# A change to a kernel

A Trainium2 kernel in Tile. Each change is traced through the code before it is run; then its result is given, and at the end why.

## The inputs

From the reference program:

~~~python
D_MODEL = 1024
BATCH = 1
SEQ = 1024
DEPTH = 1
GDN_HEADS = 4
GDN_HEAD_DIM = 128
GDN_WIDTH = GDN_HEADS * GDN_HEAD_DIM
CONV_WIDTH = 4
CHUNK = 64
SWA_HEADS = 8
SWA_HEAD_DIM = 64
SWA_WIDTH = SWA_HEADS * SWA_HEAD_DIM
DILATED_PATTERNS = ((128, 1), (512, 4), (2048, 16))
NUM_BUCKETS = 32
MAX_DISTANCE = 2048
MIX_WIDTH = GDN_WIDTH + SWA_WIDTH
IN_SIZES = (GDN_WIDTH, GDN_WIDTH, GDN_WIDTH, GDN_WIDTH, GDN_HEADS, GDN_HEADS,
            SWA_WIDTH, SWA_WIDTH, SWA_WIDTH)
IN_COLS = sum(IN_SIZES)
D_FF = ((-(-8 * D_MODEL // 3)) + 255) // 256 * 256
RMS_EPS = 1e-6
kernel_name = 'hybrid_gdn_dilated_swa_block'
_drawn_inputs = setup_inputs
def setup_inputs(seed: int = 0) -> dict:
    key = jax.random.key(seed)
    ks = jax.random.split(key, 16)
    f32 = jnp.float32
    nrm = lambda k_, shape, scale: jax.random.normal(k_, shape, f32) * scale
    dt = jnp.exp(jax.random.uniform(ks[4], (DEPTH, GDN_HEADS), f32, math.log(1e-3), math.log(1e-1)))
    return {
        'x': nrm(ks[0], (BATCH, SEQ, D_MODEL), 1.0),
        'w_in': nrm(ks[1], (DEPTH, D_MODEL, IN_COLS), D_MODEL ** -0.5),
        'conv_w': nrm(ks[2], (DEPTH, CONV_WIDTH, 3 * GDN_WIDTH), CONV_WIDTH ** -0.5),
        'a_log': jnp.log(jax.random.uniform(ks[3], (DEPTH, GDN_HEADS), f32, 1.0, 16.0)),
        'dt_bias': dt + jnp.log(-jnp.expm1(-dt)),
        'onorm_g': 1.0 + nrm(ks[5], (DEPTH, GDN_HEAD_DIM), 0.1),
        'rel_bias': nrm(ks[6], (NUM_BUCKETS, SWA_HEADS), 0.2),
        'w_out': nrm(ks[7], (DEPTH, MIX_WIDTH, D_MODEL), MIX_WIDTH ** -0.5),
        'g_mix_pre': 1.0 + nrm(ks[8], (DEPTH, D_MODEL), 0.1),
        'g_mix_post': 1.0 + nrm(ks[9], (DEPTH, D_MODEL), 0.1),
        'w_gate': nrm(ks[10], (DEPTH, D_MODEL, D_FF), D_MODEL ** -0.5),
        'w_up': nrm(ks[11], (DEPTH, D_MODEL, D_FF), D_MODEL ** -0.5),
        'w_down': nrm(ks[12], (DEPTH, D_FF, D_MODEL), D_FF ** -0.5),
        'g_ffn_pre': 1.0 + nrm(ks[13], (DEPTH, D_MODEL), 0.1),
        'g_ffn_post': 1.0 + nrm(ks[14], (DEPTH, D_MODEL), 0.1),
    }
def setup_inputs(seed=0):
    import zlib
    import numpy as np
    out = dict(_drawn_inputs(seed))
    spreads = {}
    factors = {}
    for name, (base, spread) in spreads.items():
        noise = np.random.default_rng([zlib.crc32(name.encode()), seed]).standard_normal(out[name].shape)
        drawn = base * np.exp(spread * noise) if base else spread * noise
        out[name] = __import__('jax').numpy.asarray(drawn.astype(out[name].dtype))
    for name, factor in factors.items():
        out[name] = (out[name] * factor).astype(out[name].dtype)
    return out
~~~

## The kernel

This version passes the check below. Parts that the changes do not touch are left out, as marked.

~~~python
import bisect
import math
from contextlib import ExitStack
import numpy as np
import concourse.bass as bass
import concourse.tile as tile
from concourse import mybir
from concourse._compat import with_exitstack
F32 = mybir.dt.float32
F32R = mybir.dt.float32r
BF16 = mybir.dt.bfloat16
AF = mybir.ActivationFunctionType
ALU = mybir.AluOpType
AX = mybir.AxisListType
PSUM = bass.MemoryType.PSUM
DRAM = bass.MemoryType.DRAM
P = 128
S = 1024
D = 1024
NT = S // P
KT = D // P
GH = 4
AH = 8
FF = 2816
NF = FF // P
EPS = 1e-6
GRP = 2
REV = 1152
NEG = -1.0e30
def sub(ap, dims, off=0):
    return bass.AP(tensor=ap.tensor, offset=ap.offset + off, ap=[list(d) for d in dims])
def flip(ap):
    p, (s, n) = [list(d) for d in ap.ap]
    return bass.AP(tensor=ap.tensor, offset=ap.offset + s * (n - 1), ap=[p, [-s, n]])
def _free(ap):
    n = 1
    for d in ap.shape[1:]:
        n *= d
    return n
class Event:
    def __init__(self):
        self.t = None
class Strand:
    def __init__(self, gen, prio, ready):
        self.gen, self.prio, self.ready, self.wait, self.done = gen, prio, ready, None, Event()
class Lane:
    def __init__(self):
        self.busy = []
    def place(self, ready, dur):
        i = bisect.bisect_left(self.busy, (ready, ready))
        if i and self.busy[i - 1][1] > ready:
            ready = self.busy[i - 1][1]
        while i < len(self.busy) and self.busy[i][0] < ready + dur:
            ready = max(ready, self.busy[i][1])
            i += 1
        self.busy.insert(i, (ready, ready + dur))
        if len(self.busy) > 400:
            del self.busy[:100]
        return ready + dur
class Engine:
    def __init__(self, w, real, kind):
        self.w, self.real, self.kind, self.lane = w, real, kind, Lane()
    def __getattr__(self, name):
        fn = getattr(self.real, name)
        def call(*args, **kw):
            r = fn(*args, **kw)
            self.w.note(self, name, args, kw)
            return r
        return call
class Weaver:
    def __init__(self, nc):
        self.T, self.now, self.strands = nc.tensor, 0.0, []
        self.ready, self.used, self.slots = {}, {}, {}
        self.dma, self.sp = Lane(), Lane()
    def note(self, eng, name, args, kw):
# ... lines 76 to 78 left out
        outs = [out] + [kw[k] for k in ("accum_out",) if isinstance(kw.get(k), bass.AP)]
        ins = [x for x in aps if not any(x is o for o in outs)]
        n = max(_free(x) for x in aps)
        psum = any(str(x.tensor.name) in self.psum for x in ins)
        on = [x.tensor.name for x in outs]
        r = max([self.ready.get(x.tensor.name, 0.0) for x in ins] + [self.used.get(o, 0.0) for o in on] + [0.0])
        if name == "dma_start":
            size = 4.0 * _free(out) * out.shape[0]
# ... lines 87 to 89 left out
        else:
            sc = sum(1 for x in ins if _free(x) == 1)
            if eng.kind == "A":
                d = 55 + 0.83 * n + 93 * (len(outs) - 1) + 45 * sc
            elif eng.kind == "G":
                d = 230 + 165.0 * n if ALU.pow in vals else (60 + 0.83 * n if name == "memset" else 140 + 1.7 * n)
            elif name in ("tensor_scalar", "tensor_copy", "memset") and not psum:
                d = 65 + 0.52 * n
            elif name == "reciprocal":
                d = 70 + 8.0 * (n - 1)
            else:
                d = 65 + 1.04 * n + (60 if name == "scalar_tensor_tensor" else 0)
            e = eng.lane.place(r, d)
            t = e + 100.0
        for o in on:
            self.ready[o] = max(self.ready.get(o, 0.0), t)
        for x in ins:
            self.used[x.tensor.name] = max(self.used.get(x.tensor.name, 0.0), e)
        for o in on:
            self.used[o] = max(self.used.get(o, 0.0), e)
    psum = set()
    def take(self, key, bufs, name, is_psum):
        h = self.slots.setdefault(key, [])
        if len(h) >= bufs:
            self.used[name] = self.used.get(h[-bufs], 0.0)
        h.append(name)
        if is_psum:
            self.psum.add(name)
    def free_at(self, pool, tag, bufs=None):
        bufs = bufs or pool.bufs
        h = self.slots.get((pool.name, tag), [])
        return self.used.get(h[-bufs], 0.0) if len(h) >= bufs else 0.0
    def _pe(self, out, ins, cost, first):
        r = max(self.ready.get(x.tensor.name, 0.0) for x in ins)
        if first:
            r = max(r, self.used.get(out.tensor.name, 0.0))
        self.now = max(self.now, r) + cost
        o = out.tensor.name
        self.ready[o] = self.now + 200.0
        self.used[o] = max(self.used.get(o, 0.0), self.now)
        for x in ins:
            self.used[x.tensor.name] = max(self.used.get(x.tensor.name, 0.0), self.now)
    def mm(self, out, lhsT, rhs, start=True, stop=True):
        self.T.matmul(out, lhsT, rhs, start=start, stop=stop)
        n, m = _free(rhs), _free(lhsT)
        self._pe(out, (lhsT, rhs), max(n, 256) * 0.4217 if rhs.dtype == F32R else max(n, m) * 1.667, start)
    def tr(self, out, in_, ident):
        self.T.transpose(out, in_, ident)
        self._pe(out, (in_, ident), 107.0, True)
    def spawn(self, gen, prio):
        s = Strand(gen, prio, self.now)
        self.strands.append(s)
        return s.done
    def time(self, x):
        if isinstance(x, (int, float)):
            return x
        return self.ready.get(x.tensor.name, 0.0)
    def fire(self, ev, *what):
        ev.t = max([self.now] + [self.time(x) for x in what])
    def run(self, *until):
        while not all(e.t is not None for e in until):
            best, nxt = None, None
            for s in self.strands:
                if s.wait is not None:
                    if s.wait.t is None:
                        continue
                    s.ready, s.wait = max(s.ready, s.wait.t), None
                if s.ready <= self.now:
                    if best is None or (s.prio, s.ready) < (best.prio, best.ready):
                        best = s
                elif nxt is None or s.ready < nxt:
                    nxt = s.ready
            if best is None:
                assert nxt is not None, "no strand can go on"
                self.now = nxt
                continue
            try:
                r = next(best.gen)
            except StopIteration:
                self.strands.remove(best)
                best.done.t = self.now
                continue
            best.ready = self.now
            if isinstance(r, Event):
                best.wait = r
            elif isinstance(r, (list, tuple)):
                best.ready = max([self.now] + [self.time(x) for x in r])
            else:
                best.ready += r
class Pool:
    def __init__(self, w, pool, name, bufs, is_psum):
        self.w, self.pool, self.name, self.bufs, self.is_psum = w, pool, name, bufs, is_psum
    def tile(self, shape, dtype, name, tag=None, bufs=None):
        kw = {}
        if tag is not None:
            kw["tag"] = tag
        if bufs is not None:
            kw["bufs"] = bufs
        t = self.pool.tile(shape, dtype, name=name, **kw)
        if tag is not None:
            self.w.take((self.name, tag), bufs or self.bufs, t.tensor.name, self.is_psum)
        return t
@with_exitstack
def block_kernel(ctx: ExitStack, tc: tile.TileContext, a, out):
    nc = tc.nc
    w = Weaver(nc)
    V, A, G, SY = (Engine(w, e, k) for e, k in ((nc.vector, "V"), (nc.scalar, "A"), (nc.gpsimd, "G"), (nc.sync, "S")))
    mm, tr = w.mm, w.tr
    ctx.enter_context(tc.manual_schedule(engines={mybir.EngineType.PE}))
    def split(hi, lo, src, scale=None):
        if scale is None:
            A.copy(hi, src)
            V.tensor_tensor(lo, src, hi.bitcast(F32), ALU.subtract)
        else:
            A.activation(hi, src, AF.Copy, scale=scale)
            V.scalar_tensor_tensor(lo, src, scale, hi.bitcast(F32), ALU.mult, ALU.subtract)
    def mm3(ps, lh, ll, rh, rl, first, last):
        mm(ps, lh, rh, start=first, stop=False)
        mm(ps, lh, rl, start=False, stop=False)
        mm(ps, ll, rh, start=False, stop=last)
    def pool(stack, name, bufs, space=None, side=None):
        kw = {}
        if space is not None:
            kw["space"] = space
        if side is not None:
            kw["side"] = side
        return Pool(w, stack.enter_context(tc.tile_pool(name=name, bufs=bufs, **kw)), name, bufs, space == PSUM)
    pc = pool(ctx, "pc", 1)
    dr = pool(ctx, "dr", 1, space=DRAM)
    ident = pc.tile([P, P], F32, name="ident")
    G.dma_start(ident[:], a["c_ident"])
    mhalf = pc.tile([P, 32], F32, name="mhalf")
    V.memset(mhalf[:], -0.5)
    def rstd_from(pool, ss, scale, eps, tag):
        n = ss.shape[-1]
        m = pool.tile([P, n], F32, name=tag + "_m", tag=tag + "_m")
        V.tensor_scalar(m[:], ss, scale, eps, ALU.mult, ALU.add)
        r = pool.tile([P, n], F32, name=tag + "_r", tag=tag + "_r")
        G.tensor_tensor(r[:], m[:], mhalf[:, :n], ALU.pow)
        return r
    d_kq = dr.tile([NT, P, GH, 4, 64], F32, name="d_kq")
    d_g = dr.tile([NT, P, GH, P], F32, name="d_g")
    d_kd = dr.tile([NT, P, GH, P], F32, name="d_kd")
    d_bv = dr.tile([NT, P, GH, P], F32, name="d_bv")
    d_gt = dr.tile([GH, P, S], F32, name="d_gt")
    d_mix = dr.tile([KT, P, S], F32, name="d_mix")
    d_a = dr.tile([P, 32, 64], F32, name="d_a")
    d_x = dr.tile([P, 32, 32], F32, name="d_x")
    d_xt = dr.tile([P, 32, 32], F32, name="d_xt")
    d_q = dr.tile([2, 512, S], F32, name="d_q")
    d_k = dr.tile([2, 512, S], F32, name="d_k")
    d_v = dr.tile([NT, P, AH, P], F32, name="d_v")
    d_rev = dr.tile([AH, REV], F32, name="d_rev")
    d_x2 = dr.tile([S, D], F32, name="d_x2")
    pg = ctx.enter_context(ExitStack())
    pgv = pool(pg, "pgv", 1)
    gE = pgv.tile([P, 2, 32], F32, name="gE")
    nbeg = pgv.tile([P, 32], F32, name="nbeg")
    egsw = pgv.tile([P, 32], F32, name="egsw")
    rq = pgv.tile([P, GH, NT], F32, name="rq")
    rqsw = pgv.tile([P, 32], F32, name="rqsw")
    rqs2 = pgv.tile([P, 32], F32, name="rqs2")
    onorm = pgv.tile([P, 1], F32, name="onorm")
    sh = ctx.enter_context(ExitStack())
    ph = pool(sh, "ph", 1, side="right")
    hTh = ph.tile([P, KT, S], F32R, name="hTh")
    hTl = ph.tile([P, KT, S], F32R, name="hTl")
    wp = pool(sh, "wp", 2, side="right")
    pj = pool(sh, "pj", 2, space=PSUM, side="right")
    loaded = {}
    def load_w(ci):
        if ci not in loaded:
            wr = wp.tile([P, KT, P], F32, name="wr", tag="wr")
            SY.dma_start(wr[:], a["w_in"][ci])
            wh = wp.tile([P, KT, P], F32R, name="wh", tag="wh")
            wl = wp.tile([P, KT, P], F32R, name="wl", tag="wl")
            split(wh[:], wl[:], wr[:])
            loaded[ci] = (wh, wl)
        return loaded[ci]
    def proj_half(ci, hf, sink):
        wh, wl = load_w(ci)
        yield [wl, w.free_at(pj, "pj")]
        ps = pj.tile([P, 512], F32, name="pj", tag="pj")
        sl = slice(hf * 512, hf * 512 + 512)
        for k in range(KT):
            mm3(ps[:], wh[:, k, :], wl[:, k, :], hTh[:, k, sl], hTl[:, k, sl], k == 0, k == KT - 1)
            if k < KT - 1:
                yield 0
        sink(hf, ps)
    def proj_qk(c0, m):
        dd, scale = (d_q, 0.125) if c0 == 16 else (d_k, None)
        def sink(hf, ps):
            hi = wp.tile([P, 512], F32R, name="bh", tag="bh")
            lo = wp.tile([P, 512], F32R, name="bl", tag="bl")
            split(hi[:], lo[:], flip(ps[:]) if c0 == 16 else ps[:], scale)
            c = (1 - hf if c0 == 16 else hf) * 512
            for i, z in enumerate((hi, lo)):
                SY.dma_start(dd[i, m * P:(m + 1) * P, c:c + 512], z[:].bitcast(F32))
        for hf in range(2):
            yield from proj_half(c0 + m, hf, sink)
    def proj_v(m):
        wc = [load_w(24 + 2 * m + c) for c in range(2)]
        for t in range(NT):
            yield [wc[0][1], wc[1][1], w.free_at(pj, "pj")]
            ps = pj.tile([P, 4, 64], F32, name="pj", tag="pj")
# ... lines 295 to 301 left out
            vs = wp.tile([P, 4, 2, 64], F32R, name="vs", tag="bh")
            split(vs[:, :, 0, :], vs[:, :, 1, :], ps[:])
            SY.dma_start(d_v[t, :, 4 * m:4 * m + 4, :], vs[:].rearrange("p h c d -> p h (c d)").bitcast(F32))
    def gate(h):
        def sink(hf, ps):
            st_ = wp.tile([P, 512], F32, name="gst", tag="bl")
            A.activation(st_[:], ps[:], AF.Silu)
            SY.dma_start(d_gt[h, :, hf * 512:hf * 512 + 512], st_[:])
        for hf in range(2):
            yield from proj_half(12 + h, hf, sink)
# ... lines 312 to 314 left out
    ev_gate = Event()
    s1 = ctx.enter_context(ExitStack())
    pt = pool(s1, "pt", 4, space=PSUM)
    pm = pool(s1, "pm", 2, space=PSUM)
    pl = pool(s1, "pl", 1)
    pk = pool(s1, "pk", 2)
    def const(name, shape, src):
        t = pl.tile(shape, F32, name=name)
        G.dma_start(t[:], src)
        return t
# ... lines 325 to 338 left out
    beta = pl.tile([P, GH, NT], F32, name="beta")
    nbeta = pl.tile([P, GH, NT], F32, name="nbeta")
    edec = pl.tile([P, 32], F32, name="edec")
    g = pl.tile([P, GH, NT], F32, name="g")
    attnT = pl.tile([P, 32, 64], F32, name="attnT")
    ev_g, ev_dec = Event(), Event()
    def beta_alpha():
        wb2 = pl.tile([P, KT, 16], F32R, name="wb2")
        split(wb2[:, :, 0:8], wb2[:, :, 8:16], wba[:])
        ba = pl.tile([16, S], F32, name="ba")
        for hf in range(2):
            ps = pm.tile([P, 512], F32, name="pm", tag="pm")
# ... lines 351 to 356 left out
        bp = pm.tile([P, 512], F32, name="pm", tag="pm")
# ... lines 358 to 360 left out
        eb = pl.tile([P, GH, NT], F32, name="eb")
        A.activation(eb[:], bpv[:, 0:4, :], AF.Exp, scale=-1.0)
        V.tensor_scalar(eb[:], eb[:], 1.0, None, ALU.add)
        V.reciprocal(beta[:], eb[:])
        V.tensor_scalar(nbeta[:], beta[:], -1.0, None, ALU.mult)
        y = pl.tile([P, GH, NT], F32, name="sp_y")
        V.tensor_tensor(y[:], bpv[:, 4:8, :], dtb[:].unsqueeze(2).broadcast_to([P, GH, NT]), ALU.add)
        ny = pl.tile([P, GH, NT], F32, name="sp_ny")
        V.tensor_scalar(ny[:], y[:], -1.0, None, ALU.mult)
        V.tensor_tensor(ny[:], ny[:], y[:], ALU.min)
        A.activation(ny[:], ny[:], AF.Exp)
        V.tensor_scalar(y[:], y[:], 0.0, None, ALU.max)
        den = pl.tile([P, GH, NT], F32, name="sp_den")
        V.tensor_scalar(den[:], ny[:], 2.0, None, ALU.add)
        V.reciprocal(den[:], den[:])
        V.tensor_tensor(ny[:], ny[:], den[:], ALU.mult)
        V.tensor_tensor(den[:], ny[:], ny[:], ALU.mult)
        ser = pl.tile([P, GH, NT], F32, name="sp_ser")
        V.tensor_scalar(ser[:], den[:], 2.0 / 17.0, 2.0 / 15.0, ALU.mult, ALU.add)
        for n in (13, 11, 9, 7, 5, 3, 1):
            V.tensor_tensor(ser[:], ser[:], den[:], ALU.mult)
            V.tensor_scalar(ser[:], ser[:], 2.0 / n, None, ALU.add)
        V.tensor_tensor(ser[:], ser[:], ny[:], ALU.mult)
        V.tensor_tensor(y[:], y[:], ser[:], ALU.add)
        A.activation(alog[:], alog[:], AF.Exp)
        V.scalar_tensor_tensor(g[:], y[:], -1.0, alog[:].unsqueeze(2).broadcast_to([P, GH, NT]), ALU.mult, ALU.mult)
        w.fire(ev_g, g)
        yield [g]
        gf = g[:].rearrange("p h t -> p (h t)")
        gp = pm.tile([P, 512], F32, name="pm", tag="pm")
        for i, m in enumerate((tri[:], trisw[:], tgt[:], halves[:, 0, :], halves[:, 1, :])):
            mm(gp[:, 32 * i:32 * i + 32], m, gf)
        eg = pl.tile([P, 32], F32, name="eg")
# ... lines 394 to 400 left out
        oh = pv.tile([32, REV], F32, name="oh", tag="tmp0")
        G.dma_start(oh[:], a["c_onehot"])
        rv = pv.tile([AH, REV], F32, name="rv", tag="tmp1")
        G.dma_start(rv[:], a["c_lnc"])
        rb = pv.tile([32, AH], F32, name="rb")
        G.dma_start(rb[:], a["rel_bias"])
        yield [rb, oh, rv]
        for j in range(3):
            ps = pm.tile([P, 512], F32, name="pm", tag="pm")
            sl = slice(j * 384, (j + 1) * 384)
            mm(ps[0:AH, 0:384], rb[:], oh[:, sl])
            V.tensor_tensor(rv[:, sl], ps[0:AH, 0:384], rv[:, sl], ALU.add)
            yield [w.free_at(pm, "pm")]
        SY.dma_start(d_rev[:], rv[:])
        w.fire(ev_ba)
    def conv(raw, wi):
        yc = pk.tile([P, S], F32, name="yc", tag="yc", bufs=1)
        V.tensor_scalar(yc[:], raw[:, 0:S], convw[:, wi, 0:1], None, ALU.mult)
        for j in range(1, 4):
            V.scalar_tensor_tensor(yc[:], raw[:, j:j + S], convw[:, wi, j:j + 1], yc[:], ALU.mult, ALU.add)
        return yc
    def tok_major(src, b):
        tp = pt.tile([P, 4, P], F32, name="tp", tag="tp")
        for k in range(4):
            tr(tp[:, k, :], src(4 * b + k), ident[:])
        return tp
    def sumsq(tp, ss):
        sq = pk.tile([P, 4, P], F32, name="sq4", tag="sq4", bufs=1)
        A.activation(sq[:], tp[:], AF.Square)
        V.tensor_reduce(ss, sq[:], AX.X, ALU.add)
    kqs, ev_k, ev_q = {}, [Event() for _ in range(GH)], [Event() for _ in range(GH)]
    def post_k(h, raw):
        yc = conv(raw, 4 + h)
        ys = pk.tile([P, S], F32, name="ys", tag="ys")
        A.activation(ys[:], yc[:], AF.Silu)
        kq = kqs[h] = pk.tile([P, NT, 4, 64], F32, name="kq", tag="kq")
        kn = pk.tile([P, NT, P], F32, name="kn", tag="kn")
        for b in range(2):
            yield [ys, w.free_at(pt, "tp")]
            tp = tok_major(lambda k: ys[:, k * P:(k + 1) * P], b)
            ss = pk.tile([P, 4], F32, name="ssk", tag="ssk")
            sumsq(tp, ss[:])
            rk = rstd_from(pk, ss[:], 1.0, 1e-6, "rk")
            V.tensor_tensor(kn[:, 4 * b:4 * b + 4, :], tp[:], rk[:].unsqueeze(2).broadcast_to([P, 4, P]), ALU.mult)
        for b in range(2):
            yield [kn, w.free_at(pt, "tp")]
# ... lines 447 to 449 left out
        yield ev_dec
        V.tensor_tensor(kn[:], kn[:], edec[:, h * 8:h * 8 + 8].unsqueeze(2).broadcast_to([P, NT, P]), ALU.mult)
        SY.dma_start(d_kd[:, :, h, :].rearrange("t p d -> p t d"), kn[:])
    def post_q(h, raw):
# ... lines 454 to 458 left out
        ssq = pk.tile([P, 8], F32, name="ssq", tag="ssq")
# ... lines 460 to 466 left out
    def intra(h):
        yield ev_g
        dT = []
        for i, (m_in, lhs) in enumerate(((mD, tri), (mDT, tgt))):
            rh = pk.tile([P, NT, 64], F32, name="rhd", tag="rhd")
            G.tensor_tensor(rh[:], g[:, h, :].unsqueeze(2).broadcast_to([P, NT, 64]),
                            m_in[:].unsqueeze(1).broadcast_to([P, NT, 64]), ALU.mult)
            yield [rh, w.free_at(pm, "pm")]
            dp = pm.tile([P, 512], F32, name="pm", tag="pm")
            mm(dp[:], lhs[:], rh[:].rearrange("p t j -> p (t j)"))
            if i == 0:
                dst = pk.tile([P, NT, 64], F32, name="am", tag="am")[:]
            else:
                dst = attnT[:, h * 8:h * 8 + 8, :]
            A.activation(dst, dp[:].rearrange("p (t j) -> p t j", t=NT), AF.Exp)
            G.tensor_tensor(dst, dst, m_in[:].unsqueeze(1).broadcast_to([P, NT, 64]), ALU.mult)
            dT.append(dst)
        V.tensor_tensor(dT[0], dT[0], nbeta[:, h, :].unsqueeze(2).broadcast_to([P, NT, 64]), ALU.mult)
        yield ev_q[h]
        kq = kqs[h]
        for b in range(2):
            yield [w.free_at(pm, "pm")]
            kk = pm.tile([P, 4, 2, 64], F32, name="pm", tag="pm")
# ... lines 490 to 498 left out
    def post_v(h, raw):
        yc = conv(raw, 8 + h)
        ys = pk.tile([P, S], F32, name="ys", tag="ys")
        A.activation(ys[:], yc[:], AF.Silu)
        yield ev_g
        kn = pk.tile([P, NT, P], F32, name="kn", tag="kn")
        for b in range(2):
            yield [ys, w.free_at(pt, "tp")]
            tp = tok_major(lambda k: ys[:, k * P:(k + 1) * P], b)
            V.tensor_tensor(kn[:, 4 * b:4 * b + 4, :], tp[:],
                            beta[:, h, 4 * b:4 * b + 4].unsqueeze(2).broadcast_to([P, 4, P]), ALU.mult)
        SY.dma_start(d_bv[:, :, h, :].rearrange("t p d -> p t d"), kn[:])
    def inverse():
        rp = pm.tile([P, 512], F32, name="pm", tag="pm")
# ... lines 513 to 515 left out
        la = pv.tile([P, 32, 32], F32, name="la", tag="tmp0")
        for cb in range(4):
            SY.dma_start(la[cb * 32:(cb + 1) * 32, :, :],
                         d_a[cb * 32:(cb + 1) * 32, :, (cb % 2) * 32:(cb % 2) * 32 + 32].rearrange("i u j -> u i j"))
        X = pv.tile([P, 32, 32], F32, name="X")
        G.dma_start(X[:], a["c_id32"].partition_broadcast(P))
        for k in range(31):
            n, m = 31 - k, k + 1
            tm = pv.tile([P, 256], F32, name="tm", tag="tm", bufs=2)
            tv = tm[:, 0:n * m].rearrange("p (i j) -> p i j", j=m)
            V.tensor_tensor(tv, la[:, k + 1:, k:k + 1].broadcast_to([P, n, m]),
                            X[:, k:k + 1, 0:m].broadcast_to([P, n, m]), ALU.mult)
            V.tensor_tensor(X[:, k + 1:, 0:m], X[:, k + 1:, 0:m], tv, ALU.add)
        xt = pv.tile([P, 32, 32], F32, name="xtr", tag="tmp1")
        V.tensor_copy(xt[:], X[:].rearrange("p i j -> p j i"))
        SY.dma_start(d_x[:], X[:])
        SY.dma_start(d_xt[:], xt[:])
        B = pv.tile([P, 32, 64], F32, name="B")
        V.memset(B[:], 0.0)
        uz = pv.tile([P, 32, 32], F32, name="uz", tag="tmp1")
        V.memset(uz[:], 0.0)
        a21 = pv.tile([P, 32, 32], F32, name="a21", tag="tmp0")
# ... lines 538 to 540 left out
            SY.dma_start(B[cb * 32:(cb + 1) * 32, :, b * 32:b * 32 + 32],
                         d_x[cb * 32:(cb + 1) * 32].rearrange("u i j -> i u j"))
            if b:
                SY.dma_start(uz[cb * 32:(cb + 1) * 32, :, :],
                             d_xt[cb * 32:(cb + 1) * 32].rearrange("u i j -> i u j"))
        yield [B, uz, a21]
        for q in range(4):
            sl = slice(q * 8, q * 8 + 8)
            yield [w.free_at(pm, "pm")]
            zp = pm.tile([P, 8, 32], F32, name="pm", tag="pm")
            for u in range(8):
                for c in range(2):
                    o = c * 64
                    mm(zp[o:o + 32, u, :], a21[o:o + 64, q * 8 + u, :], uz[o:o + 64, q * 8 + u, :])
            zz = pv.tile([P, 8, 64], F32, name="zz", tag="zz", bufs=2)
# ... lines 556 to 560 left out
            t2 = pm.tile([P, 8, 32], F32, name="pm", tag="pm")
            for u in range(8):
                for c in range(2):
                    o = c * 64
                    mm(t2[o:o + 64, u, :], zz[o:o + 32, u, :], B[o:o + 32, q * 8 + u, 0:32])
            V.tensor_tensor(B[:, sl, 0:32], B[:, sl, 0:32], t2[:], ALU.add)
            yield [B]
            for b in range(2):
                yield [w.free_at(pm, "pm")]
                gg = pm.tile([P, 4, 2, 64], F32, name="pm", tag="pm")
# ... lines 571 to 576 left out
                gs = pv.tile([P, 4, P], F32, name="gs", tag="gs", bufs=2)
# ... lines 578 to 580 left out
    def raw_sink(raw):
        def sink(hf, ps):
            A.copy(raw[:, 3 + hf * 512:3 + hf * 512 + 512], ps[:])
        return sink
    def new_raw():
        raw = pk.tile([P, 3 + S], F32, name="raw", tag="raw")
        V.memset(raw[:, 0:3], 0.0)
        return raw
    done_inv = Event()
    def chained_inverse(evs):
        for e in evs:
            yield e
        yield from inverse()
        w.fire(done_inv)
    def main():
# ... lines 596 to 600 left out
        def chunks(item):
            kind, i = item
            return [24 + 2 * i, 25 + 2 * i] if kind == "bv" else [base[kind] + i]
        def ahead(n):
            if n < len(order):
                for c in chunks(order[n]):
                    load_w(c)
        yield ev_h[0]
        raws = [new_raw(), new_raw()]
        for hf in range(2):
            if hf:
                yield ev_h[1]
            for i, c in enumerate((4, 0)):
                yield from proj_half(c, hf, raw_sink(raws[i]))
        w.spawn(post_k(0, raws[0]), 1)
        w.spawn(beta_alpha(), 2)
        fin = [w.spawn(post_q(0, raws[1]), 1), w.spawn(intra(0), 3)]
        ahead(2)
        for n in range(2, len(order)):
            kind, i = order[n]
            ahead(n)
            if kind in ("k", "q", "v"):
                raw = new_raw()
                for hf in range(2):
                    yield from proj_half(base[kind] + i, hf, raw_sink(raw))
                    if hf == 0:
                        ahead(n + 1)
                if kind == "k":
                    w.spawn(post_k(i, raw), 1)
                elif kind == "q":
                    fin += [w.spawn(post_q(i, raw), 1), w.spawn(intra(i), 3)]
                    if i == GH - 1:
                        w.spawn(chained_inverse(fin), 3)
                else:
                    ev_post.append(w.spawn(post_v(i, raw), 1))
                    if i == GH - 1:
                        w.fire(ev_inv)
            elif kind == "bv":
                yield from proj_v(i)
                w.fire(ev_v[i], d_v)
            elif kind == "gate":
                yield from gate(i)
            else:
                yield from proj_qk(base[kind], i)
                if kind == "bk":
                    w.fire(ev_qk[i], d_q, d_k)
            ahead(n + 1)
        w.fire(ev_gate)
    with ExitStack() as s0:
        px = pool(s0, "px", 3)
        gb = px.tile([P, D], F32, name="gb", bufs=1)
        G.dma_start(gb[:], a["g_mix_pre"].partition_broadcast(P))
        def norm_in():
            for t in range(NT):
                xt = px.tile([P, D], F32, name="xt", tag="xt")
                SY.dma_start(xt[:], a["x"][t * P:(t + 1) * P, :])
                sq = px.tile([P, D], BF16, name="sq", tag="sq", bufs=1)
                ss = px.tile([P, 1], F32, name="ss", tag="ss")
# ... lines 659 to 664 left out
                for b in range(2):
                    yield [w.free_at(pt, "tp")]
                    tp = pt.tile([P, 4, P], F32, name="tp", tag="tp")
# ... lines 668 to 671 left out
                if t % 4 == 3:
                    w.fire(ev_h[t // 4], hTl)
        done_in = w.spawn(norm_in(), 0)
        ev_main = w.spawn(main(), 9)
        w.run(done_in)
    pv = pool(s1, "pv", 1)
    w.fire(ev_pv)
    w.run(ev_inv, done_inv, ev_ba)
    w.run(*ev_post)
    s1.close()
    s2 = ctx.enter_context(ExitStack())
    at = pool(s2, "at", 2)
    sc = s2.enter_context(ExitStack())
    ch = pool(sc, "ch", 2)
    sps = s2.enter_context(ExitStack())
    pa = [[pool(sps, n, 1, space=PSUM)] for n in ("pS", "pT", "pV")]
    scp = ctx.enter_context(ExitStack())
    cp = pool(scp, "cp", 1, space=PSUM)
    def bank(i, shape, name):
        pa[i].append(pa[i].pop(0))
        return pa[i][-1].tile(shape, F32, name=name, tag=name)
    def bank_at(i, name):
        return w.free_at(pa[i][0], name)
    st = ch.tile([P, GH, P], F32, name="state", bufs=1)
    V.memset(st[:], 0.0)
    def chain_load(t):
        kq = ch.tile([P, GH, 4, 64], F32, name="ckq", tag="ckq")
        SY.dma_start(kq[:], d_kq[t])
        gg = ch.tile([P, GH, P], F32, name="cg", tag="cg")
        SY.dma_start(gg[:], d_g[t])
        kd = ch.tile([P, GH, P], F32, name="ckd", tag="ckd")
        SY.dma_start(kd[:], d_kd[t])
        bv = ch.tile([P, GH, P], F32, name="cbv", tag="cbv")
        SY.dma_start(bv[:], d_bv[t])
        return kq, gg, kd, bv
    def chain():
        late = None
        nxt = chain_load(0)
        for t in range(NT):
            kq, gg, kd, bv = nxt
            if t + 1 < NT:
                nxt = chain_load(t + 1)
            o = ch.tile([P, GH, P], F32, name="o", tag="o")
            for c in range(2):
                nat = slice(c * 64, c * 64 + 64)
                sw = slice(64 - c * 64, 128 - c * 64)
                us = [h * 8 + t for h in range(GH)]
                yield [kq, st, w.free_at(cp, "p1")]
                p1 = cp.tile([P, GH, P], F32, name="p1", tag="p1")
                for h in range(GH):
                    mm(p1[:, h, :], kq[:, h, 2 * c:2 * c + 2, :], st[:, h, :])
                R = ch.tile([P, GH, P], F32, name="R", tag="R", bufs=1)
                for h in range(GH):
                    V.scalar_tensor_tensor(R[nat, h, :], p1[nat, h, :], nbeg[nat, us[h]:us[h] + 1], bv[nat, h, :],
                                           ALU.mult, ALU.add)
                G.tensor_tensor(st[:], st[:], gE[:, c, t::8].unsqueeze(2).broadcast_to([P, GH, P]), ALU.mult)
                yield [R, gg, w.free_at(cp, "p2")]
                p2 = cp.tile([P, GH, P], F32, name="p2", tag="p2")
                for h in range(GH):
                    mm(p2[:, h, :], gg[nat, h, :], R[nat, h, :])
                vn = ch.tile([P, GH, P], F32, name="vn", tag="vn", bufs=1)
                A.copy(vn[nat, :, :], p2[nat, :, :])
                for h in range(GH):
                    A.activation(o[sw, h, :], p1[sw, h, :], AF.Copy, scale=egsw[sw, us[h]:us[h] + 1])
                yield [vn, kd, w.free_at(cp, "p3")]
                p3 = cp.tile([P, GH, P], F32, name="p3", tag="p3")
                for h in range(GH):
                    mm(p3[:, h, :], kd[nat, h, :], vn[nat, h, :])
                V.tensor_tensor(st[:], st[:], p3[:], ALU.add)
                V.tensor_tensor(o[sw, :, :], o[sw, :, :], p2[sw, :, :], ALU.add)
                if c == 0 and late is not None:
                    yield [late[1], w.free_at(cp, "p2")]
                    chain_out(*late)
                    late = None
            chain_norm(o, t)
            late = (t, o)
        yield [o]
        chain_out(*late)
    ev_o = [Event() for _ in range(NT)]
    def chain_norm(o, t):
        sq = ch.tile([P, GH, P], F32, name="osq", tag="ot", bufs=1)
        A.activation(sq[:], o[:], AF.Square)
        ss = ch.tile([P, GH], F32, name="oss", tag="oss")
        V.tensor_reduce(ss[:], sq[:], AX.X, ALU.add)
        V.tensor_tensor(ss[:], ss[:], rqs2[:, t::8], ALU.mult)
        r = rstd_from(ch, ss[:], 1.0, EPS, "on")
        V.tensor_tensor(r[:], r[:], rqsw[:, t::8], ALU.mult)
        V.tensor_tensor(o[:], o[:], r[:].unsqueeze(2).broadcast_to([P, GH, P]), ALU.mult)
    def chain_out(t, o):
        tp = cp.tile([P, GH, 2, 64], F32, name="otp", tag="p2")
        for h in range(GH):
            tr(tp[:, h, :, :], o[:, h, :], ident[:])
        ot = ch.tile([P, GH, 2, 64], F32, name="ot", tag="ot", bufs=1)
        for c in range(2):
            A.activation(ot[:, :, c, :], tp[:, :, 1 - c, :], AF.Copy, scale=onorm[:])
        SY.dma_start(d_mix[0:4, :, t * P:(t + 1) * P].rearrange("h p j -> p h j"),
                     ot[:].rearrange("p h c j -> p h (c j)"))
        w.fire(ev_o[t], d_mix)
    def head_load(hd, kl):
        m, e = hd // 2, hd % 2
        r0 = hd * 64
        qs = at.tile([P, S], F32R, name="qs", tag="qs")
        G.dma_start(qs[0:64, :], d_q[e, r0:r0 + 64, :])
        G.dma_start(qs[64:128, :], d_q[1 - e, r0:r0 + 64, :])
        ks = at.tile([P, S], F32R, name="ks", tag="ks")
        G.dma_start(ks[0:64, :], d_k[0, r0:r0 + 64, :])
        G.dma_start(ks[64:128, :], d_k[0, r0:r0 + 64, :])
        if e == 0:
            kl = at.tile([P, S], F32R, name="kl", tag="kl")
            G.dma_start(kl[:], d_k[1, m * P:(m + 1) * P, :])
        strip = at.tile([P, S], F32, name="strip", tag="strip", bufs=1)
        SY.dma_start(strip[:], sub(d_rev[:], [[1, P], [1, S]], hd * REV))
        v = at.tile([P, NT, P], F32R, name="v", tag="v")
# ... lines 785 to 787 left out
    def attention():
        cur = {}
        rows = {}
        pts = {}
        def scores(hd, I):
            qs, ks, kl, strip, v = cur[hd]
            half = slice(64 * (hd % 2), 64 * (hd % 2) + 64)
            W = (I + 1) * P
            Sr = at.tile([P, S], F32, name="Sr", tag="Sr", bufs=3)
            nb = (W + 511) // 512
            mx = at.tile([P, 2], F32, name="mx", tag="mx", bufs=3)
            for b in range(nb):
                n = min(512, W - b * 512)
                sl = slice(b * 512, b * 512 + n)
                yield [qs, ks, kl, bank_at(0, "pS")]
                ps = bank(0, [P, 512], "pS")
                mm(ps[:, 0:n], qs[:, S - W:S - W + P], ks[:, sl], True, False)
                mm(ps[:, 0:n], qs[half, S - W:S - W + P], kl[half, sl], False, True)
                V.tensor_tensor_reduce(out=Sr[:, sl], in0=ps[:, 0:n],
                                       in1=strip[:, S - W + b * 512:S - W + b * 512 + n],
                                       scale=-1.0, scalar=3.0e38, op0=ALU.add, op1=ALU.min,
                                       accum_out=mx[:, b:b + 1])
            if nb == 2:
                V.tensor_tensor(mx[:, 0:1], mx[:, 0:1], mx[:, 1:2], ALU.min)
            sm = at.tile([P, 1], F32, name="sm", tag="sm", bufs=3)
            A.activation(Sr[:, 0:W], Sr[:, 0:W], AF.Exp, scale=-1.0, bias=mx[:, 0:1], accum_out=sm[:])
            V.reciprocal(sm[:], sm[:])
            if W > 512:
                V.tensor_scalar(Sr[:, 0:W], Sr[:, 0:W], sm[:], None, ALU.mult)
            else:
                G.tensor_tensor(Sr[:, 0:W], Sr[:, 0:W], sm[:].broadcast_to([P, W]), ALU.mult)
            rows[hd, I] = Sr
        def turn(hd, I):
            Sr = rows.pop((hd, I))
            g_, i = I // 2, I % 2
            c = (1 - i) * P
            for j in range(0, I + 1, 4):
                n = min(4, I + 1 - j)
                yield [Sr, bank_at(1, "pT")]
                tp = bank(1, [P, 4, P], "pT")
                for k in range(n):
                    tr(tp[:, k, :], Sr[:, (j + k) * P:(j + k + 1) * P], ident[:])
                for q in range(0, n, 2):
                    key = (hd, g_, (j + q) // 2)
                    if key not in pts:
                        pts[key] = [at.tile([P, 2, 256], F32R, name=nm, tag=nm, bufs=6) for nm in ("pth", "ptl")]
# ... lines 834 to 837 left out
        def values(hd, g_):
            v = cur[hd][4]
            m, e = hd // 2, hd % 2
            yield [v, pts[hd, g_, g_][1], bank_at(2, "pV")]
            po = bank(2, [P, 256], "pV")
            J = 2 * g_ + 1
            for j in range(J + 1):
                c = 256 if j < J else P
                hi, lo = pts[hd, g_, j // 2]
                mm(po[:, 0:c], v[:, j, :], hi[:, j % 2, 0:c], j == 0, False)
                mm(po[:, 0:c], v[:, j, :], lo[:, j % 2, 0:c], False, j == J)
                if j % 2:
                    del pts[hd, g_, j // 2]
            tmp = at.tile([64, 256], F32, name="ptmp", tag="ptmp")
            A.copy(flip(tmp[:]), po[64:128, :])
            V.tensor_tensor(flip(tmp[:]), po[0:64, :], flip(tmp[:]), ALU.add)
            SY.dma_start(d_mix[4 + m, 64 * e:64 * e + 64, g_ * 256:(g_ + 1) * 256], tmp[:])
            w.fire(ev_att[hd][g_], d_mix)
        units = [(hd, I) for hd in range(AH) for I in range(NT)]
        ahead = 2
        pending = None
        kl = None
        for n in range(len(units) + ahead):
            if n < len(units):
                hd, I = units[n]
                if I == 0 and hd not in cur:
# ... lines 864 to 866 left out
                    kl = cur[hd][2]
                if I == 4 and hd + 1 < AH and ev_qk[(hd + 1) // 2].t is not None and ev_v[(hd + 1) // 4].t is not None:
                    cur[hd + 1] = head_load(hd + 1, kl)
                    kl = cur[hd + 1][2]
                yield from scores(hd, I)
            if n >= ahead:
                hd, I = units[n - ahead]
                for z in turn(hd, I):
                    if z is not None:
                        yield z
                    elif pending is not None:
                        yield from values(*pending)
                        pending = None
                if I % 2:
                    pending = (hd, I // 2)
        yield from values(*pending)
    done_chain = w.spawn(chain(), 0)
    done_att = w.spawn(attention(), 5)
    w.run(ev_main, done_chain)
    scp.close()
    sc.close()
    sh.close()
    for i, n in enumerate(("pS2", "pT2")):
        pa[i].append(pool(sps, n, 1, space=PSUM))
    so = ctx.enter_context(ExitStack())
    po_ = pool(so, "po", 1, side="right")
    pr = pool(so, "pr", 2, side="right")
    pw = pool(so, "pw", 2, space=PSUM, side="right")
    pT3 = pool(so, "pT3", 1, space=PSUM, side="right")
    woh = po_.tile([P, KT, D], F32R, name="woh")
    wol = po_.tile([P, KT, D], F32R, name="wol")
    for k in range(KT):
        wr = po_.tile([P, D], F32, name="wor", tag="wor", bufs=2)
        SY.dma_start(wr[:], a["w_out"][k])
        split(woh[:, k, :], wol[:, k, :], wr[:])
    gpost = pr.tile([P, D], F32, name="gpost", bufs=1)
    G.dma_start(gpost[:], a["g_mix_post"].partition_broadcast(P))
    gpre = pr.tile([P, D], F32, name="gpre", bufs=1)
# ... lines 905 to 911 left out
    def mix_load():
        for t in range(NT):
# ... lines 914 to 919 left out
            mx_ = pr.tile([P, KT, P], F32, name="mx", tag="mx", bufs=1)
            SY.dma_start(mx_[:], d_mix[:, :, tl].rearrange("k p j -> p k j"))
            gt = pr.tile([P, GH, P], F32, name="gt", tag="gt", bufs=1)
            SY.dma_start(gt[:], d_gt[:, :, tl].rearrange("k p j -> p k j"))
            V.tensor_tensor(mx_[:, 0:4, :], mx_[:, 0:4, :], gt[:], ALU.mult)
            mh = pr.tile([P, KT, P], F32R, name="mh", tag="mh")
            ml = pr.tile([P, KT, P], F32R, name="ml", tag="ml")
# ... lines 927 to 929 left out
    def out_proj():
        for t in range(NT):
# ... lines 932 to 935 left out
            yt = pr.tile([P, D], F32, name="y3", tag="y3")
            for b in range(2):
                bs = slice(b * 512, b * 512 + 512)
                yield [wol, w.free_at(pw, "pw")]
                ps = pw.tile([P, 512], F32, name="pw", tag="pw")
# ... lines 941 to 945 left out
                if b:
                    w.fire(ev_mm[t])
            w.spawn(residual(t, yt), 2)
    def residual(t, yt):
        tl = slice(t * P, (t + 1) * P)
        xt = pr.tile([P, D], F32, name="x3", tag="x3", bufs=1)
        SY.dma_start(xt[:], a["x"][tl, :])
        sq = po_.tile([P, D], F32, name="sq3", tag="wor", bufs=2)
        ss = pr.tile([P, 1], F32, name="ss3", tag="ss3")
        A.activation(sq[:], yt[:], AF.Square, accum_out=ss[:])
        r = rstd_from(pr, ss[:], 1.0 / D, EPS, "n3")
        V.scalar_tensor_tensor(yt[:], yt[:], r[:], gpost[:], ALU.mult, ALU.mult)
        V.tensor_tensor(xt[:], xt[:], yt[:], ALU.add)
        SY.dma_start(d_x2[tl, :], xt[:])
        ss = pr.tile([P, 1], F32, name="ss4", tag="ss4")
# ... lines 961 to 964 left out
        for b in range(2):
            yield [yt, w.free_at(pT3, "tp3")]
            tp = pT3.tile([P, 4, P], F32, name="tp3", tag="tp3")
# ... lines 968 to 970 left out
        w.fire(ev_tr[t], h2[1])
    w.spawn(mix_load(), 1)
    done_op = w.spawn(out_proj(), 6)
    w.run(done_att)
    sps.close()
    s2.close()
    pg.close()
    s4 = ctx.enter_context(ExitStack())
    ph2 = pool(s4, "h2", 1)
    h2.append(ph2.tile([P, KT, S], F32R, name="h2h"))
    h2.append(ph2.tile([P, KT, S], F32R, name="h2l"))
# ... lines 982 to 984 left out
    def load3(pool, src, tag, bufs):
        wr = pool.tile([P, D], F32, name="w4r", tag="w4r", bufs=2)
        SY.dma_start(wr[:], src)
        wh = pool.tile([P, D], F32R, name=tag + "h", tag=tag + "h", bufs=bufs)
        wl = pool.tile([P, D], F32R, name=tag + "l", tag=tag + "l", bufs=bufs)
        split(wh[:], wl[:], wr[:])
        return wh, wl
    fw = {}
    def load_gu(f_, nm):
        if f_ < NF and (f_, nm) not in fw:
            fw[f_, nm] = load3(pgw, a[nm][f_], "gu", 2)
# ... lines 996 to 998 left out
    def hidden(ft, hf, pg_, pu_):
        sl = slice(hf * 512, hf * 512 + 512)
        if hf == 0:
            hid[ft] = [p4["w"].tile([P, S], F32R, name=nm, tag=nm, bufs=4) for nm in ("hh", "hl")]
        hh, hl = hid[ft]
        sg = p4["w"].tile([P, 512], F32, name="sg", tag="sg")
        A.activation(sg[:], pg_[:], AF.Silu)
        V.tensor_tensor(sg[:], pu_[:], sg[:], ALU.mult)
        split(hh[:, sl], hl[:, sl], sg[:])
    def gate_up(ft):
# ... lines 1009 to 1011 left out
        for i, (nm, hf) in enumerate(order):
# ... lines 1013 to 1019 left out
            ps = pgu.tile([P, 512], F32, name=nm, tag=nm)
# ... lines 1021 to 1034 left out
    def down(fts, first, last):
        f, gl, pd, pw4 = p4["f"], p4["gl"], p4["pd"], p4["w"]
        for t in range(NT):
            tl = slice(t * P, (t + 1) * P)
            yield [hid[fts[-1]][1], wds[fts[-1]][1], w.free_at(pd, "pd")]
            ps = pd.tile([P, 2, 512], F32, name="pd", tag="pd")
# ... lines 1041 to 1050 left out
            if last:
                x2 = pw4.tile([P, D], F32, name="x2", tag="w4r", bufs=2)
                SY.dma_start(x2[:], d_x2[tl, :])
                jk = pw4.tile([P, D], BF16, name="jk", tag="sg")
                ss = pw4.tile([P, 1], F32, name="ss5", tag="ss5")
# ... lines 1056 to 1060 left out
    def ffn():
        n = NF // 2
        yield from gate_up(0)
        for gi in range(n):
            yield from gate_up(2 * gi + 1)
            if gi + 1 < n:
                yield from gate_up(2 * gi + 2)
            if gi < n - 2:
                yield from down([2 * gi, 2 * gi + 1], gi == 0, False)
        yield from down(list(range(NF - 4, NF)), False, True)
# ... lines 1071 to 1078 left out
    p4["f"] = p4["p"].tile([P, NT, D], F32, name="f")
    p4["gl"] = p4["p"].tile([P, D], F32, name="gl")
# ... lines 1081 to 1083 left out
def _bucket(d):
    if d < 16:
        return d
    return min(31, 16 + int(math.log(d / 16.0) / math.log(128.0) * 16.0))
def _constants():
    f = np.float32
    i = np.arange(P)
    same = (i[:, None] // 64) == (i[None, :] // 64)
# ... lines 1092 to 1107 left out
    return {
# ... lines 1109 to 1116 left out
        "c_id64": np.tile(np.eye(64, dtype=f), (2, 1)),
        "c_fold": np.tile(np.eye(8, dtype=f), (2, 1)),
# ... lines 1119 to 1122 left out
def _chunks(w):
    n = w.shape[1] // P
    return np.ascontiguousarray(w.reshape(KT, P, n, P).transpose(2, 1, 0, 3))
# ... lines 1126 to 1147 left out
def kernel(**inputs):
# ... lines 1149 to 1152 left out
    for name, v in _layout({k: np.asarray(v) for k, v in inputs.items()}).items():
        v = np.ascontiguousarray(v)
        arrays["in_" + name] = v
        args[name] = nc.dram_tensor("in_" + name, v.shape, mybir.dt.from_np(v.dtype), kind="ExternalInput").ap()
    o = nc.dram_tensor("out_0", (S, D), F32, kind="ExternalOutput").ap()
# ... lines 1158 to 1162 left out
~~~

## The check

Each version is built for the chip and then run in the instruction-level simulator with its race detector on. The run must end, and the outputs must be finite and agree with the reference within bounds. A version can fail by a data race, a semaphore race, a deadlock, NaN or inf, wrong values, a read of memory that it has not written, or a refusal by the build. The simulator fills memory that was never written with NaN and refuses most reads of bytes that still belong to an earlier tile. Tile gives a tile its slot at its first write; tiles of one tag take their slots in the order in which the code first writes them, while other ready work may be reordered; a deadlock over slots is found when the kernel is built.

## Change 1, to the kernel above

~~~diff
--- before.py
+++ after.py
@@ -27,6 +27,7 @@
 GRP = 2
 REV = 1152
 NEG = -1.0e30
+MARGIN = 1500.0
 def sub(ap, dims, off=0):
     return bass.AP(tensor=ap.tensor, offset=ap.offset + off, ap=[list(d) for d in dims])
 def flip(ap):
@@ -43,6 +44,7 @@
 class Strand:
     def __init__(self, gen, prio, ready):
         self.gen, self.prio, self.ready, self.wait, self.done = gen, prio, ready, None, Event()
+        self.margin = 0.0
 class Lane:
     def __init__(self):
         self.busy = []
@@ -101,6 +103,7 @@
                 d = 65 + 1.04 * n + (60 if name == "scalar_tensor_tensor" else 0)
             e = eng.lane.place(r, d)
             t = e + 100.0
+        self.lastend = e
         for o in on:
             self.ready[o] = max(self.ready.get(o, 0.0), t)
         for x in ins:
@@ -153,27 +156,27 @@
                 if s.wait is not None:
                     if s.wait.t is None:
                         continue
-                    s.ready, s.wait = max(s.ready, s.wait.t), None
-                if s.ready <= self.now:
+                    s.ready, s.wait = s.wait.t, None
+                if s.ready + s.margin <= self.now:
                     if best is None or (s.prio, s.ready) < (best.prio, best.ready):
                         best = s
-                elif nxt is None or s.ready < nxt:
-                    nxt = s.ready
+                elif nxt is None or s.ready < nxt.ready:
+                    nxt = s
             if best is None:
                 assert nxt is not None, "no strand can go on"
-                self.now = nxt
-                continue
+                best = nxt
+                self.now = max(self.now, nxt.ready)
             try:
                 r = next(best.gen)
             except StopIteration:
                 self.strands.remove(best)
                 best.done.t = self.now
                 continue
-            best.ready = self.now
+            best.ready, best.margin = self.now, 0.0
             if isinstance(r, Event):
-                best.wait = r
+                best.wait, best.margin = r, MARGIN
             elif isinstance(r, (list, tuple)):
-                best.ready = max([self.now] + [self.time(x) for x in r])
+                best.ready, best.margin = max(self.time(x) for x in r), MARGIN
             else:
                 best.ready += r
 class Pool:
@@ -195,7 +198,7 @@
     w = Weaver(nc)
     V, A, G, SY = (Engine(w, e, k) for e, k in ((nc.vector, "V"), (nc.scalar, "A"), (nc.gpsimd, "G"), (nc.sync, "S")))
     mm, tr = w.mm, w.tr
-    ctx.enter_context(tc.manual_schedule(engines={mybir.EngineType.PE}))
+    ctx.enter_context(tc.manual_schedule(engines={mybir.EngineType.PE, mybir.EngineType.DVE}))
     def split(hi, lo, src, scale=None):
         if scale is None:
             A.copy(hi, src)
@@ -519,13 +522,14 @@
                          d_a[cb * 32:(cb + 1) * 32, :, (cb % 2) * 32:(cb % 2) * 32 + 32].rearrange("i u j -> u i j"))
         X = pv.tile([P, 32, 32], F32, name="X")
         G.dma_start(X[:], a["c_id32"].partition_broadcast(P))
-        for k in range(31):
-            n, m = 31 - k, k + 1
-            tm = pv.tile([P, 256], F32, name="tm", tag="tm", bufs=2)
-            tv = tm[:, 0:n * m].rearrange("p (i j) -> p i j", j=m)
-            V.tensor_tensor(tv, la[:, k + 1:, k:k + 1].broadcast_to([P, n, m]),
-                            X[:, k:k + 1, 0:m].broadcast_to([P, n, m]), ALU.mult)
-            V.tensor_tensor(X[:, k + 1:, 0:m], X[:, k + 1:, 0:m], tv, ALU.add)
+        with tc.high_priority():
+            for k in range(31):
+                n, m = 31 - k, k + 1
+                tm = pv.tile([P, 256], F32, name="tm", tag="tm", bufs=2)
+                tv = tm[:, 0:n * m].rearrange("p (i j) -> p i j", j=m)
+                V.tensor_tensor(tv, la[:, k + 1:, k:k + 1].broadcast_to([P, n, m]),
+                                X[:, k:k + 1, 0:m].broadcast_to([P, n, m]), ALU.mult)
+                V.tensor_tensor(X[:, k + 1:, 0:m], X[:, k + 1:, 0:m], tv, ALU.add)
         xt = pv.tile([P, 32, 32], F32, name="xtr", tag="tmp1")
         V.tensor_copy(xt[:], X[:].rearrange("p i j -> p j i"))
         SY.dma_start(d_x[:], X[:])
~~~

### Trace

1. The hunks, in order.
 - `MARGIN = 1500.0` and `Strand.margin`: host-side numbers.
 - `self.lastend = e` in `note`: a host-side attribute.
 - `Weaver.run`: a strand is preferred only if `s.ready + s.margin <= self.now`. Otherwise the strand with the smallest `ready` runs and `now` moves to its time. A list or Event yield now sets the margin to 1500.
 - `manual_schedule(engines={PE, DVE})`: the VectorE stream also keeps code order. This touches every tag that VectorE writes first: `raw`, `yc`, `kn`, `wl`, `R`, `Sr`, `mx`, `tm`, `xtr`, `uz`.
 - `inverse`: the 31-step loop moves under `tc.high_priority()`, with the same operands.

2. Does `self.lastend = e` read an unbound name? Lines 87 to 89 of the DMA branch are left out. The next printed lines already store `e` in `self.used` on both branches, so it is bound. Nothing printed reads `lastend`.

3. Can the new `run` choose badly? With `best` None, `nxt` is a Strand whose `wait` was cleared. `best = nxt` and `now = max(now, nxt.ready)` are well formed, and `max(self.time(x) for x in r)` has at least one item in every printed yield. A strand whose Event has not fired is still skipped by `continue`. The function orders emission only, and Tile derives the dependencies from whatever order results. The margin lets `main` (priority 9) emit more before a waiting strand resumes. A fresh strand has margin 0.0, so it runs at the next yield, but never before one.

4. The inverse loop. At k=0, n*m = 31. At k=15, 16*16 = 256, which exactly fills `tm` of [P, 256]. At k=30, n*m = 31. Each `tv` is written and then read by the next VectorE line, so with `bufs=2` the write at k+2 follows the read at k in code order. `la` and `X` are filled by DMAs that precede the loop. The shapes are unchanged. The skill page on VectorE says a same-engine read after write needs a semaphore; Tile generates these from its tracking, and no line bypasses it. This hunk closes.

5. Now the manual VectorE stream. A first write that takes a recycled slot must wait for every accessor of the old tile. If an accessor is a VectorE instruction later in code order, an in-order VectorE can never reach it. Each VectorE-first tag with a tile held across yields therefore needs a check: is the last VectorE read of tile n emitted before the first write of tile n+bufs?

6. Attention. `Sr` has `bufs=3`. Unit n emits `scores(n)`, then `turn(n-2)`. The first write at n takes the slot of n-3, whose `turn` was emitted during unit n-1. At n=3, tile 0 was transposed in unit 2. At n=63, tile 60 was turned in unit 62. `mx` and `sm` are consumed within `scores`. `strip` has one buffer and is loaded at I == 4 while rows 4 to 7 still read the old one, but its first writer is an SY DMA and VectorE needs the new strip only at the next head. There is no cycle here.

7. Chain. `R` (`bufs=1`) is read by the `p2` matmuls before the next half writes it. `p1`, `p2` and `p3` are written by TensorE, and their readers are emitted before the next `p1`, `p2` or `p3`. `late` releases `o` of t-1 in half 0 of t, before `o` of t+1. This is ordered.

8. Projection side, tag `raw`, pool `pk` with 2 buffers. `new_raw` does `V.memset(raw[:, 0:3], 0.0)`, so VectorE is the first writer. Its readers are in `conv`: `V.tensor_scalar(yc[:], raw[:, 0:S], ...)` and three `V.scalar_tensor_tensor` lines, all VectorE.
 - `raws = [new_raw(), new_raw()]` takes slots 0 and 1.
 - After the four `proj_half` calls: `w.spawn(post_k(0, raws[0]), 1)`, the `beta_alpha` spawn, then `post_q(0, raws[1])` and `intra(0)`. `spawn` only appends a Strand; `conv` is emitted only at a `next()` of the generator, which happens in `run`.
 - `main` does not yield there. `ahead(2)` calls `load_w` without a yield, the loop starts at n=2, `ahead(2)` does nothing new, and for kind k, q or v `raw = new_raw()` follows at once.
 
 The third memset is therefore emitted while neither `conv` of heads-0 k and q has been emitted.

9. Does a yield or priority fix that order? The first yield after the spawns is inside `proj_half` of item 2, after `new_raw()`. The VectorE order is: memset of raw 2, then `conv(raws[0])`, `conv(raws[1])`. The memset needs slot 0 or 1, and each is released only after its `conv`. With VectorE automatic, the conv lines could be placed ahead of the memset, which is how the earlier kernel got through. With VectorE in code order, the memset waits on instructions behind it on its own engine. That is a cycle independent of timing.

10. What is `order[2]`? Lines 596 to 600 are left out, so the list is not visible. The cycle needs k, q or v at index 2. The printed lines treat items 0 and 1 as k and q of head 0, while `chained_inverse(fin)` starts only after q of the last head and needs all k and q work. The preload idiom also suits another projection. A gate or attention projection there would yield before the next `new_raw` and let both convs out.

11. Later trips of the same tag. After item n is spawned, `new_raw` for n+1 takes the slot of item n-1, whose `conv` was emitted at a yield in the projection of n. This is fine, so only the initial pair is exposed.

12. Tag `wl`, 2 buffers, first written by VectorE in `split`. `ahead(n + 1)` at `hf == 0` loads one chunk into the slot of n-1, which is safe. If n+1 is a `bv` item it loads two chunks, and the second waits for the TensorE reads of item n's second half, emitted later. TensorE could then meet transposes whose `tp` slots need later VectorE reads. Again `order` decides, and it is hidden.

13. Tags `tmp1` and `kn`. `xtr` follows `rv`, whose VectorE adds are in `beta_alpha`, spawned at priority 2 and started long before `inverse`. `kn` of a third user follows the `edec` product of the first, gated by `ev_dec`. Both depend on modelled times; no certain fault is found.

14. Weighing. The only certain-order fault is the memset of the third `raw` ahead of both `conv` calls on an in-order VectorE with two slots, conditional on a k, q or v item at index 2. It would be met when the kernel is built, before any value is computed. No new unordered access or unwritten read was found. The forecast is a slot deadlock found by the build.

Verdict before the run: it deadlocks (chance of passing: 20 in 100).

### Result

The version deadlocked.

~~~text
DeadlockException: Deadlock detected!
Tile raw_472 (needed by I-473, InstMemset from kernel.py::68) is waiting for a slot of tag 'raw' (without tag= or offset=, a tile's tag is its name) of pool 'pk' (bufs=2); all of that tag's slots are held by raw_268, raw_270.
Tile wr_931 (needed by I-932, InstDMACopy from kernel.py::68) is waiting for a slot of tag 'wr' (without tag= or offset=, a tile's tag is its name) of pool 'wp' (bufs=2); all of that tag's slots are held by wr_642, wr_850.
Tile wh_852 (needed by I-854, InstTensorCopy from kernel.py::68) is waiting for a slot of tag 'wh' (without tag= or offset=, a tile's tag is its name) of pool 'wp' (bufs=2); all of that tag's slots are held by wh_468, wh_644.
If the tiles on a line above must be live at the same time, raise bufs= for their tag or give some of them another tag.
  line 1162, in kernel: with tile.TileContext(nc, schedule_with_timeline_sim=True) as tc:
~~~

## Trying a fix

Step 8 found it: I-473, the memset of `raw_472`, precedes the `conv` calls freeing `raw_268` and `raw_270`. The `wr` and `wh` waits likely follow from it. Repair: yield before `new_raw()`. If a `bv` item follows a k, q or v item, step 12's two-chunk preload may have the same slip; defer it to the item's end.

~~~diff
--- before.py
+++ after.py
@@ -621,4 +621,5 @@
         fin = [w.spawn(post_q(0, raws[1]), 1), w.spawn(intra(0), 3)]
         ahead(2)
+        yield 0
         for n in range(2, len(order)):
             kind, i = order[n]
@@ -628,5 +629,5 @@
                 for hf in range(2):
                     yield from proj_half(base[kind] + i, hf, raw_sink(raw))
-                    if hf == 0:
+                    if hf == 0 and n + 1 < len(order) and len(chunks(order[n + 1])) == 1:
                         ahead(n + 1)
                 if kind == "k":
~~~

After `yield 0`, the fresh strands at priorities 1 to 3 have margin 0.0 and run before `main` at 9, so `conv(raws[0])` precedes the third memset. A `bv` preload then displaces only weights whose matmuls are emitted. No buffer is added. The risk is a hidden second cycle: `kn` or `kq` held across yields, or a preload in left-out lines. Chance of passing: 66 in 100.

The patched version passed the check.

The run confirms that the patched version builds and agrees with the reference in the simulator; it was not run on a chip. The first hunk cures the fault: TensorE and VectorE both stay in code order, and no check is loosened. The third `raw` tile needs one slot, and the printed `post_k` calls `conv` before its first yield; where `post_q` calls it is left out. The second was not tested alone, and whether a `bv` item ever follows a k, q or v item rests on the left-out `order`. It gives up the early preload for such an item.

## Why change 1 failed

Tiles of one tag take their slots at their first writes, in the order of the code, and a manually scheduled engine keeps code order. So, where the new first write and the last readers of the tile that is replaced are on that engine, the readers have to be emitted first. The rule comes from the statement of Tile under the check and from the change. Before the change, VectorE was free to take the convs ahead of the memset.

On a chip. The build stops while the instructions are being ordered, so no program exists and nothing reaches a chip.

The trace in hindsight. The forecast was right. Steps 8 and 9 decided it, and they hold.

Step 10 rested on the left-out lines that fill `order`. The message settles its condition: a third `raw` tile is asked for while the initial pair is still held, which also fits step 11.

Step 12's doubt over `wl` stays open as to the failing version, since the order of `bv` items is hidden. The patched version closes that path by leaving a two-chunk preload to the end of the item. Step 13 relied on modelled times; the patched version keeps VectorE in code order and passed, so no cycle over `tmp1` or `kn` arose in its order of emission.

The list in step 1 is not complete. It leaves out tags that VectorE also writes first, such as `ssk`, `oss` and `rk_m`, and `xtr` and `uz` are names of tiles whose tag is `tmp1`. The forecast does not turn on this.

To carry over. When a change pins an engine to code order, look at each tag whose slot its instructions wait for, directly or through another engine. Check that the release of that slot needs no instruction of the pinned engine that comes later than the one that waits. It is enough if, on every tag, the last accessors of the tile being replaced, readers and writers, are emitted before the new first write. Where the accessors sit in a spawned generator, count each from the `next()` that emits it, not from the `spawn` line.
